# Expert gate phase: transposing the picked indices during the expert rows, and sharing the one-hot building between ScalarE and VectorE

A Trainium2 kernel in raw Bass, reviewed for correctness before it was run.

## The reference

~~~python
import math
import jax, jax.numpy as jnp
from jax import lax
import numpy as np
D_MODEL = 1024
BATCH = 1
SEQ = 256
DEPTH = 2
MIX_WIDTH = D_MODEL
GROUP_WIDTH = MIX_WIDTH // 4
HEAD_DIM = 64
H_A = GROUP_WIDTH // HEAD_DIM
H_IDX = 4
D_IDX = 64
TOPK_MAX = 256
H_B = GROUP_WIDTH // HEAD_DIM
MLA_Q_RANK = 256
MLA_KV_RANK = 128
MLA_NOPE = 64
MLA_ROPE = 32
MLA_V = 64
ROPE_THETA = 10000.0
H_C = GROUP_WIDTH // HEAD_DIM
S5_GROUP_CH = 16
S5_GROUPS = GROUP_WIDTH // S5_GROUP_CH
S5_STATE = 64
REL_BUCKETS = 32
REL_MAX_DIST = 128
PEER_HEADS = 8
PEER_KEYS = 128
PEER_N = PEER_KEYS * PEER_KEYS
PEER_DKEY = 256
PEER_TOPK = 16
PEER_CHUNK = 128
Q_BLOCK = 128
EPS = 1e-6
IN_SIZES = (H_A * HEAD_DIM, H_A * HEAD_DIM, H_A * HEAD_DIM,
            H_IDX * D_IDX, D_IDX, H_IDX,
            MLA_Q_RANK, MLA_KV_RANK, MLA_ROPE,
            H_C * HEAD_DIM, H_C * HEAD_DIM, H_C * HEAD_DIM, H_C,
            GROUP_WIDTH)
IN_WIDTH = sum(IN_SIZES)
kernel_name = "hybrid_dsa_mla_fox_s5_peer_block"
def rmsnorm(x, g):
    xf = x.astype(jnp.float32)
    y = xf * lax.rsqrt(jnp.mean(xf * xf, axis=-1, keepdims=True) + EPS)
    return (y * g.astype(jnp.float32)).astype(x.dtype)
def rel_bucket(n):
    max_exact = REL_BUCKETS // 2
    n = jnp.maximum(n, 0)
    nf = jnp.maximum(n, 1).astype(jnp.float32)
    log_ratio = jnp.log(nf / max_exact) / math.log(REL_MAX_DIST / max_exact)
    large = max_exact + (log_ratio * (REL_BUCKETS - max_exact)).astype(jnp.int32)
    return jnp.where(n < max_exact, n, jnp.minimum(large, REL_BUCKETS - 1))
def rope(x, pos):
    half = x.shape[-1] // 2
    freqs = ROPE_THETA ** (-jnp.arange(half, dtype=jnp.float32) / half)
    ang = pos.astype(jnp.float32)[..., None] * freqs
    cos, sin = jnp.cos(ang)[:, :, None, :], jnp.sin(ang)[:, :, None, :]
    x1, x2 = x[..., :half], x[..., half:]
    return jnp.concatenate([x1 * cos - x2 * sin, x1 * sin + x2 * cos], axis=-1).astype(x.dtype)
def blocked_causal_attention(q, k, v, scale, bias_fn=None):
    S = q.shape[1]
    outs = []
    for i in range(S // Q_BLOCK):
        q0, q1 = i * Q_BLOCK, (i + 1) * Q_BLOCK
        logits = jnp.einsum('bqhd,bkhd->bhqk', q[:, q0:q1], k[:, :q1]).astype(jnp.float32) * scale
        if bias_fn is not None:
            logits = logits + bias_fn(q0, q1)
        causal = (q0 + jnp.arange(Q_BLOCK))[:, None] >= jnp.arange(q1)[None, :]
        logits = jnp.where(causal, logits, -jnp.inf)
        p = jax.nn.softmax(logits, axis=-1).astype(v.dtype)
        outs.append(jnp.einsum('bhqk,bkhd->bqhd', p, v[:, :q1]))
    return jnp.concatenate(outs, axis=1)
def dsa_attention(q, k, v, q_idx, k_idx, w_idx, positions, rel_bias):
    S = q.shape[1]
    topk = min(TOPK_MAX, S // 4)
    scale = HEAD_DIM ** -0.5
    gather = jax.vmap(lambda table, idx: table[idx])
    outs = []
    for i in range(S // Q_BLOCK):
        q0, q1 = i * Q_BLOCK, (i + 1) * Q_BLOCK
        kk = min(topk, q1)
        tq = q0 + jnp.arange(Q_BLOCK)
        causal = tq[:, None] >= jnp.arange(q1)[None, :]
        dots = jnp.einsum('bqhd,bkd->bqhk', q_idx[:, q0:q1], k_idx[:, :q1])
        score = jnp.einsum('bqh,bqhk->bqk', w_idx[:, q0:q1], jax.nn.relu(dots)).astype(jnp.float32)
        score = jnp.where(causal, score, -jnp.inf)
        _, sel = lax.top_k(score, kk)
        valid = sel <= tq[None, :, None]
        k_sel = gather(k, sel)
        v_sel = gather(v, sel)
        dist = positions[:, q0:q1, None] - gather(positions, sel)
        bias = jnp.swapaxes(rel_bias[rel_bucket(dist)], -1, -2)
        logits = (jnp.einsum('bqhd,bqkhd->bqhk', q[:, q0:q1], k_sel).astype(jnp.float32) * scale
                  + bias.astype(jnp.float32))
        logits = jnp.where(valid[:, :, None, :], logits, -jnp.inf)
        p = jax.nn.softmax(logits, axis=-1).astype(v.dtype)
        outs.append(jnp.einsum('bqhk,bqkhd->bqhd', p, v_sel))
    return jnp.concatenate(outs, axis=1)
def mla_attention(cq, ckv, kr, q_norm_g, kv_norm_g, w_uq, w_ukv, positions):
    B, S, _ = cq.shape
    q = (rmsnorm(cq, q_norm_g) @ w_uq).reshape(B, S, H_B, MLA_NOPE + MLA_ROPE)
    kv = (rmsnorm(ckv, kv_norm_g) @ w_ukv).reshape(B, S, H_B, MLA_NOPE + MLA_V)
    q = jnp.concatenate([q[..., :MLA_NOPE], rope(q[..., MLA_NOPE:], positions)], axis=-1)
    k_rope = jnp.broadcast_to(rope(kr[:, :, None, :], positions), (B, S, H_B, MLA_ROPE))
    k = jnp.concatenate([kv[..., :MLA_NOPE], k_rope], axis=-1)
    v = kv[..., MLA_NOPE:]
    return blocked_causal_attention(q, k, v, (MLA_NOPE + MLA_ROPE) ** -0.5)
def forgetting_attention(q, k, v, f_logit, b_f):
    log_f = jax.nn.log_sigmoid(f_logit.astype(jnp.float32) + b_f.astype(jnp.float32))
    cum = jnp.swapaxes(jnp.cumsum(log_f, axis=1), 1, 2)
    def bias_fn(q0, q1):
        return cum[:, :, q0:q1, None] - cum[:, :, None, :q1]
    return blocked_causal_attention(q, k, v, HEAD_DIM ** -0.5, bias_fn)
def _complex_scan_combine(e1, e2):
    a1r, a1i, b1r, b1i = e1
    a2r, a2i, b2r, b2i = e2
    return (a2r * a1r - a2i * a1i,
            a2r * a1i + a2i * a1r,
            a2r * b1r - a2i * b1i + b2r,
            a2r * b1i + a2i * b1r + b2i)
def s5_layer(u, A_re, A_im, log_dt, B_re, B_im, C_re, C_im, D, w_glu, b_glu):
    Bsz, S, _ = u.shape
    f32 = jnp.float32
    u32 = u.astype(f32)
    ug = u32.reshape(Bsz, S, S5_GROUPS, S5_GROUP_CH)
    lam_re, lam_im = A_re.astype(f32), A_im.astype(f32)
    dt = jnp.exp(log_dt.astype(f32))[:, None]
    mag = jnp.exp(lam_re * dt)
    a_re, a_im = mag * jnp.cos(lam_im * dt), mag * jnp.sin(lam_im * dt)
    den = lam_re * lam_re + lam_im * lam_im
    coef_re = ((a_re - 1.0) * lam_re + a_im * lam_im) / den
    coef_im = (a_im * lam_re - (a_re - 1.0) * lam_im) / den
    Br, Bi = B_re.astype(f32), B_im.astype(f32)
    bb_re = coef_re[..., None] * Br - coef_im[..., None] * Bi
    bb_im = coef_re[..., None] * Bi + coef_im[..., None] * Br
    bu_re = jnp.einsum('bsgh,gph->bsgp', ug, bb_re)
    bu_im = jnp.einsum('bsgh,gph->bsgp', ug, bb_im)
    elems = (jnp.broadcast_to(a_re, bu_re.shape), jnp.broadcast_to(a_im, bu_im.shape), bu_re, bu_im)
    _, _, x_re, x_im = lax.associative_scan(_complex_scan_combine, elems, axis=1)
    y = (jnp.einsum('bsgp,ghp->bsgh', x_re, C_re.astype(f32))
         - jnp.einsum('bsgp,ghp->bsgh', x_im, C_im.astype(f32)))
    y = y.reshape(Bsz, S, GROUP_WIDTH) + D.astype(f32) * u32
    g = jax.nn.gelu(y)
    out = g * jax.nn.sigmoid(g @ w_glu.astype(f32) + b_glu.astype(f32))
    return out.astype(u.dtype)
def hybrid_mixer(h, positions, rel_bias, w_in, mla_q_norm_g, mla_kv_norm_g, mla_w_uq, mla_w_ukv,
                 fox_b_f, s5_A_re, s5_A_im, s5_log_dt, s5_B_re, s5_B_im, s5_C_re, s5_C_im, s5_D,
                 s5_w_glu, s5_b_glu, group_norm_g, w_out):
    B, S, _ = h.shape
    proj = h @ w_in
    cuts = [int(v) for v in np.cumsum(IN_SIZES)[:-1]]
    (a_q, a_k, a_v, i_q, i_k, i_w, b_cq, b_ckv, b_kr,
     c_q, c_k, c_v, c_f, d_u) = jnp.split(proj, cuts, axis=-1)
    def heads(t, n):
        return t.reshape(B, S, n, -1)
    y_a = dsa_attention(heads(a_q, H_A), heads(a_k, H_A), heads(a_v, H_A),
                        heads(i_q, H_IDX), i_k, i_w, positions, rel_bias)
    y_b = mla_attention(b_cq, b_ckv, b_kr, mla_q_norm_g, mla_kv_norm_g, mla_w_uq, mla_w_ukv, positions)
    y_c = forgetting_attention(heads(c_q, H_C), heads(c_k, H_C), heads(c_v, H_C), c_f, fox_b_f)
    y_d = s5_layer(d_u, s5_A_re, s5_A_im, s5_log_dt, s5_B_re, s5_B_im, s5_C_re, s5_C_im, s5_D,
                   s5_w_glu, s5_b_glu)
    groups = jnp.stack([y_a.reshape(B, S, GROUP_WIDTH), y_b.reshape(B, S, GROUP_WIDTH),
                        y_c.reshape(B, S, GROUP_WIDTH), y_d], axis=2)
    groups = rmsnorm(groups, group_norm_g.reshape(4, GROUP_WIDTH))
    return groups.reshape(B, S, MIX_WIDTH) @ w_out
def peer_ffn(h, w_q, sk1, sk2, u_tab, v_tab):
    B, S, Dm = h.shape
    t = h.reshape(-1, Dm)
    T = t.shape[0]
    q = (t @ w_q).reshape(T, PEER_HEADS, 2, PEER_DKEY // 2)
    s1 = jnp.einsum('thd,kd->thk', q[:, :, 0], sk1).astype(jnp.float32)
    s2 = jnp.einsum('thd,kd->thk', q[:, :, 1], sk2).astype(jnp.float32)
    v1, i1 = lax.top_k(s1, PEER_TOPK)
    v2, i2 = lax.top_k(s2, PEER_TOPK)
    cand = (v1[..., :, None] + v2[..., None, :]).reshape(T, PEER_HEADS, PEER_TOPK * PEER_TOPK)
    vc, ic = lax.top_k(cand, PEER_TOPK)
    expert = (jnp.take_along_axis(i1, ic // PEER_TOPK, axis=-1) * PEER_KEYS
              + jnp.take_along_axis(i2, ic % PEER_TOPK, axis=-1))
    gate = jax.nn.softmax(vc, axis=-1)
    def chunk(args):
        tc, ec, gc = args
        a = jnp.einsum('td,thkd->thk', tc, u_tab[ec]).astype(jnp.float32)
        w = (gc * jax.nn.gelu(a)).astype(tc.dtype)
        return jnp.einsum('thk,thkd->td', w, v_tab[ec])
    n_chunks = T // PEER_CHUNK
    y = lax.map(chunk, (t.reshape(n_chunks, PEER_CHUNK, Dm),
                        expert.reshape(n_chunks, PEER_CHUNK, PEER_HEADS, PEER_TOPK),
                        gate.reshape(n_chunks, PEER_CHUNK, PEER_HEADS, PEER_TOPK)))
    return y.reshape(B, S, Dm)
def setup_inputs(seed: int = 0) -> dict:
    key = jax.random.key(seed)
    keys = jax.random.split(key, 40)
    counter = [0]
    f32 = jnp.float32
    def nk():
        k = keys[counter[0]]
        counter[0] += 1
        return k
    def nrm(shape, scale):
        return jax.random.normal(nk(), shape, f32) * scale
    def gain(shape):
        return 1.0 + nrm(shape, 0.05)
    L = DEPTH
    x = nrm((BATCH, SEQ, D_MODEL), 1.0)
    c = nrm((BATCH, D_MODEL), 1.0)
    offs = jax.random.randint(nk(), (BATCH, 1), 0, 1024, dtype=jnp.int32)
    positions = offs + jnp.arange(SEQ, dtype=jnp.int32)[None, :]
    rel_bias = nrm((REL_BUCKETS, H_A), 0.5)
    ada_w = nrm((L, D_MODEL, 6 * D_MODEL), 0.5 * D_MODEL ** -0.5)
    ada_b = nrm((L, 6 * D_MODEL), 0.01)
    norm1_g = gain((L, D_MODEL))
    w_in = nrm((L, D_MODEL, IN_WIDTH), D_MODEL ** -0.5)
    mla_q_norm_g = gain((L, MLA_Q_RANK))
    mla_kv_norm_g = gain((L, MLA_KV_RANK))
    mla_w_uq = nrm((L, MLA_Q_RANK, H_B * (MLA_NOPE + MLA_ROPE)), MLA_Q_RANK ** -0.5)
    mla_w_ukv = nrm((L, MLA_KV_RANK, H_B * (MLA_NOPE + MLA_V)), MLA_KV_RANK ** -0.5)
    fox_b_f = jax.random.uniform(nk(), (L, H_C), f32, 1.0, 4.0)
    s5_A_re = -0.5 + nrm((L, S5_GROUPS, S5_STATE), 0.01)
    s5_A_im = jnp.pi * jnp.arange(S5_STATE, dtype=f32) + nrm((L, S5_GROUPS, S5_STATE), 0.01)
    s5_log_dt = jax.random.uniform(nk(), (L, S5_GROUPS), f32, math.log(1e-3), math.log(1e-1))
    s5_B_re = nrm((L, S5_GROUPS, S5_STATE, S5_GROUP_CH), S5_GROUP_CH ** -0.5)
    s5_B_im = nrm((L, S5_GROUPS, S5_STATE, S5_GROUP_CH), S5_GROUP_CH ** -0.5)
    s5_C_re = nrm((L, S5_GROUPS, S5_GROUP_CH, S5_STATE), S5_STATE ** -0.5)
    s5_C_im = nrm((L, S5_GROUPS, S5_GROUP_CH, S5_STATE), S5_STATE ** -0.5)
    s5_D = nrm((L, GROUP_WIDTH), 1.0)
    s5_w_glu = nrm((L, GROUP_WIDTH, GROUP_WIDTH), GROUP_WIDTH ** -0.5)
    s5_b_glu = nrm((L, GROUP_WIDTH), 0.01)
    group_norm_g = gain((L, MIX_WIDTH))
    w_out = nrm((L, MIX_WIDTH, D_MODEL), MIX_WIDTH ** -0.5)
    norm2_g = gain((L, D_MODEL))
    peer_w_q = nrm((L, D_MODEL, PEER_HEADS * PEER_DKEY), D_MODEL ** -0.5)
    peer_subkeys1 = nrm((L, PEER_KEYS, PEER_DKEY // 2), (PEER_DKEY // 2) ** -0.5)
    peer_subkeys2 = nrm((L, PEER_KEYS, PEER_DKEY // 2), (PEER_DKEY // 2) ** -0.5)
    peer_u = nrm((L, PEER_N, D_MODEL), D_MODEL ** -0.5)
    peer_v = nrm((L, PEER_N, D_MODEL), 1.0)
    final_g = gain((D_MODEL,))
    return {"x": x, "c": c, "positions": positions, "rel_bias": rel_bias,
            "ada_w": ada_w, "ada_b": ada_b, "norm1_g": norm1_g, "w_in": w_in,
            "mla_q_norm_g": mla_q_norm_g, "mla_kv_norm_g": mla_kv_norm_g,
            "mla_w_uq": mla_w_uq, "mla_w_ukv": mla_w_ukv, "fox_b_f": fox_b_f,
            "s5_A_re": s5_A_re, "s5_A_im": s5_A_im, "s5_log_dt": s5_log_dt,
            "s5_B_re": s5_B_re, "s5_B_im": s5_B_im, "s5_C_re": s5_C_re, "s5_C_im": s5_C_im,
            "s5_D": s5_D, "s5_w_glu": s5_w_glu, "s5_b_glu": s5_b_glu,
            "group_norm_g": group_norm_g, "w_out": w_out, "norm2_g": norm2_g,
            "peer_w_q": peer_w_q, "peer_subkeys1": peer_subkeys1, "peer_subkeys2": peer_subkeys2,
            "peer_u": peer_u, "peer_v": peer_v, "final_g": final_g}
def reference(x, c, positions, rel_bias, ada_w, ada_b, norm1_g, w_in, mla_q_norm_g, mla_kv_norm_g,
              mla_w_uq, mla_w_ukv, fox_b_f, s5_A_re, s5_A_im, s5_log_dt, s5_B_re, s5_B_im,
              s5_C_re, s5_C_im, s5_D, s5_w_glu, s5_b_glu, group_norm_g, w_out, norm2_g,
              peer_w_q, peer_subkeys1, peer_subkeys2, peer_u, peer_v, final_g):
    for l in range(DEPTH):
        mod = jax.nn.silu(c) @ ada_w[l] + ada_b[l]
        sh1, sc1, g1, sh2, sc2, g2 = jnp.split(mod[:, None, :], 6, axis=-1)
        h = rmsnorm(x, norm1_g[l]) * (1.0 + sc1) + sh1
        x = x + g1 * hybrid_mixer(h, positions, rel_bias, w_in[l], mla_q_norm_g[l], mla_kv_norm_g[l],
                                  mla_w_uq[l], mla_w_ukv[l], fox_b_f[l], s5_A_re[l], s5_A_im[l],
                                  s5_log_dt[l], s5_B_re[l], s5_B_im[l], s5_C_re[l], s5_C_im[l],
                                  s5_D[l], s5_w_glu[l], s5_b_glu[l], group_norm_g[l], w_out[l])
        h = rmsnorm(x, norm2_g[l]) * (1.0 + sc2) + sh2
        x = x + g2 * peer_ffn(h, peer_w_q[l], peer_subkeys1[l], peer_subkeys2[l], peer_u[l], peer_v[l])
    return rmsnorm(x, final_g)
_drawn_inputs = setup_inputs
def setup_inputs(seed=0):
    import zlib
    import numpy as np
    out = dict(_drawn_inputs(seed))
    spreads = {}
    factors = {'mla_q_norm_g': 2.748, 's5_A_re': 8.0, 's5_b_glu': 5.42}
    for name, (base, spread) in spreads.items():
        noise = np.random.default_rng([zlib.crc32(name.encode()), seed]).standard_normal(out[name].shape)
        drawn = base * np.exp(spread * noise) if base else spread * noise
        out[name] = __import__('jax').numpy.asarray(drawn.astype(out[name].dtype))
    for name, factor in factors.items():
        out[name] = (out[name] * factor).astype(out[name].dtype)
    return out
~~~

## The kernel before

This version passed the check below.

Parts that the change does not touch are left out, as marked.

~~~python
from contextlib import ExitStack
import numpy as np
import concourse.bass as bass
from concourse import mybir
F32 = mybir.dt.float32
F32R = mybir.dt.float32r
I32 = mybir.dt.int32
U32 = mybir.dt.uint32
ALU = mybir.AluOpType
ACT = mybir.ActivationFunctionType
AX_X = mybir.AxisListType.X
P = 128
DEPTH = 2
D = 1024
KT = D // P
T = 256
TT = T // P
GW = 256
HEADS = 4
HD = 64
KV_RANK = 128
NOPE = 64
ROPE = 32
EPS = 1e-6
TOPK = 64
BUCKETS = 32
MAX_DIST = 128
NS5 = 8
C5 = 32
PH = 8
PK = 16
KEYS = 128
BIG = 1.0e30
TAKEN = -3.0e38
BLOCK = KT * P
RING = 4
SPLIT = 4
IN_NAMES = ["a_q", "a_k", "a_v", "i_q", "i_k", "i_w", "b_cq", "b_ckv", "b_kr", "c_q", "c_k", "c_v", "c_f", "d_u"]
IN_SIZES = [GW, GW, GW, HEADS * HD, HD, HEADS, GW, KV_RANK, ROPE, GW, GW, GW, HEADS, GW]
IN_AT = dict(zip(IN_NAMES, [(int(e - s), int(e)) for e, s in zip(np.cumsum(IN_SIZES), IN_SIZES)]))
PERM = [0, 2, 1, 3]
MIX_BLOCKS = ["du0", "du1", "iq0", "iq1", "ik", "B0", "aq0", "aq1", "ak0", "ak1", "B1", "av0", "av1",
              "cq0", "cq1", "ckv", "kr", "fq0", "fq1", "fk0", "fk1", "fv0", "fv1", "UQ", "UKV"]
ADA = 6 * KT
PQ = 2 * PH
MIX = len(MIX_BLOCKS) + KT
LAYER_BLOCKS = MIX + PQ + 2 * KEYS
N_MAIN = ADA + DEPTH * LAYER_BLOCKS
N_BLOCKS = N_MAIN + (DEPTH - 1) * ADA
EARLY = PQ + KEYS + SPLIT
LATE = KEYS - SPLIT
REGIONS = [("ss1", "act")]
REGIONS += [(n, "act") for n in ["du0", "du1", "iq0", "iq1", "ik", "aq0", "aq1", "ak0", "ak1", "av0", "av1", "iwcf",
                                 "cq0", "cq1", "ckv", "krA", "krB", "fq0", "ssq", "sskv", "fq1", "fk0", "fk1", "fv0", "fv1",
                                 "fcum"]]
REGIONS += [(f"qB{h}", "dve") for h in range(HEADS)] + [(f"kB{h}", "act") for h in range(HEADS)]
REGIONS += [("vB0", "act"), ("vB1", "act")]
REGIONS += [("y5_0", "dve"), ("y5_1", "dve"), ("glu0", "act"), ("glu1", "act"), ("ss5", "act")]
REGIONS += [(f"yt{n}", "act") for n in range(6)]
REGIONS += [(f"out{m}", "dve") for m in range(KT)] + [("ss2", "act")]
for _h in range(PH + 1):
    REGIONS += [(f"pq{_h}_{w}", "act") for w in range(2) if _h < PH]
    REGIONS += [(f"sc{_h - 1}_{i}", "act") for i in range(TT) if _h]
REGIONS += [(f"tr{i}", "act") for i in range(3 * TT)]
N_REG = len(REGIONS)
REG_POS = {n: i for i, (n, _) in enumerate(REGIONS)}
PER_TAKER = {w: sum(t == w for _, t in REGIONS) for w in ("act", "dve")}
def taken_count(layer, name):
    i = REG_POS[name]
    w = REGIONS[i][1]
    return w, layer * PER_TAKER[w] + sum(t == w for _, t in REGIONS[:i + 1])
def columns(sizes):
    at, out = 0, {}
    for name, n in sizes:
        out[name] = (at, at + n)
        at += n
    return out, at
CONST_AT, N_CONST = columns([("ident", P), ("ones", P), ("iota", P),
                             ("freq", 3), ("phase", 3), ("mul", 3), ("thr", BUCKETS - 1), ("neghalf", TT)])
MIXC_AT, N_MIXC = columns([("utri", TT * T), ("causal", P + T), ("time", T)])
SMALL_AT, N_SMALL = columns([("n1g", KT), ("n2g", KT), ("adab", ADA), ("qg", 2), ("kvg", 1), ("gng", KT), ("lre", NS5),
                             ("lim", NS5), ("ldt", NS5), ("D", 2), ("bglu", 2), ("iwcf", KT * 8), ("bf", HEADS),
                             ("sk1", P), ("sk2", P)])
VEC_AT, N_VEC = columns([("c", KT), ("fg", KT), ("rel", BUCKETS * HEADS)])
INV2PI = float(np.float32(1 / (2 * np.pi)))
TWOPI = 6.283185
PI = 3.1415925
MAGIC = 12582912.0
# ... lines 89 to 120 left out
def build(nc, stream, s5w, consts, mixc, small, vec, pos, x_in, out):
    with ExitStack() as ctx:
        def sb(name, shape, dt=F32):
            return ctx.enter_context(nc.sbuf_tensor(name, shape, dt))
        def sem(name):
            return ctx.enter_context(nc.semaphore(name))
        base = (nc.sbuf_base + 31) // 32 * 32
        ctx.enter_context(nc.sbuf_tensor("slab", [P, 20480], F32))
        def at_byte(name, at, shape, dt=F32):
            return nc.alloc_sbuf_tensor_at(name, [P] + shape, dt, offset=base + at, align_bytes=32)
        KB = 1024
        ring = at_byte("ring", 0, [RING, BLOCK])
        split_hi = at_byte("split_hi", 16 * KB, [SPLIT, BLOCK], F32R)
        split_lo = at_byte("split_lo", 32 * KB, [SPLIT, BLOCK], F32R)
        tables = at_byte("tables", 16 * KB, [HEADS * (P + T) + 3 * T])
        KM = at_byte("KM", 26 * KB, [N_MIXC])
        s5raw = at_byte("s5raw", 32 * KB, [1024])
        hT = at_byte("hT", 48 * KB, [KT, T])
        h_hi = at_byte("h_hi", 48 * KB, [KT, T], F32R)
        w_hi = at_byte("w_hi", 48 * KB, [SPLIT, T], F32R)
        w_lo = at_byte("w_lo", 52 * KB, [SPLIT, T], F32R)
        stage = at_byte("stage", 56 * KB, [2048])
        h_lo = at_byte("h_lo", 56 * KB, [KT, T], F32R)
        hots = [at_byte("hots0", 56 * KB, [2, 8, P]), at_byte("hots1", 72 * KB, [2, 8, P])]
        ada_ring = at_byte("ada_ring", 56 * KB, [2, BLOCK])
        pick = at_byte("pick", 64 * KB, [3, T])
        res = at_byte("res", 67 * KB, [TT, 3, P])
        ada_acc = at_byte("ada_acc", 64 * KB, [BLOCK])
        zeros = at_byte("zeros", 70 * KB, [P])
        ynT = hT
        t5 = tables[:, 0:HEADS * (P + T)].rearrange("p (q s) -> p q s", q=HEADS)
        rope = tables[:, HEADS * (P + T):].rearrange("p (r t) -> p r t", r=3)
        xT = sb("xT", [P, KT, T])
        grid = sb("grid", [P, KEYS * T])
        K = sb("K", [P, N_CONST])
        S = sb("S", [P, DEPTH, N_SMALL])
        V = sb("V", [P, N_VEC])
        mod2 = sb("mod2", [P, DEPTH, ADA])
        tiny = sb("tiny", [P, 216])
        def g(at, *shape):
            n = int(np.prod(shape))
            v = grid[:, at:at + n]
# ... lines 163 to 262 left out
        FIRST = BUCKETS - 1 - 4 * (ADA // KT)
# ... lines 264 to 275 left out
        bank = ctx.enter_context(nc.psum_tensor("bank", [P, 8, 512], F32))
# ... lines 277 to 297 left out
        logits_ready, logits_taken, max_ready, probs_ready = (sem(n) for n in ("logits_ready", "logits_taken", "max_ready", "probs_ready"))
        pt_ready, pt_taken, pv_done, pv_taken = sem("pt_ready"), sem("pt_taken"), sem("pv_done"), sem("pv_taken")
        yss_ready, yrs_ready, yn_ready = sem("yss_ready"), sem("yrs_ready"), sem("yn_ready")
        kr_ready = sem("kr_ready")
        gate_max, gate_exp, picked, pick_ready = sem("gate_max"), sem("gate_exp"), sem("picked"), sem("pick_ready")
        a_ready, gelu_done = sem("a_ready"), sem("gelu_done")
        hot_ready, hot_used, g_ready, w_ready = sem("hot_ready"), sem("hot_used"), sem("g_ready"), sem("w_ready")
        x_done = sem("x_done")
        out_ready, out_stored = sem("out_ready"), sem("out_stored")
        dve_step, act_step, zero_ready = sem("dve_step"), sem("act_step"), sem("zero_ready")
        dist_ready, ge_ready, diag_ready, bucket_added, t5_ready = (sem(n) for n in ("dist_ready", "ge_ready", "diag_ready", "bucket_added", "t5_ready"))
        hotA = [t[:, 0, :, :] for t in hots]
        hotB = [t[:, 1, :, :] for t in hots]
        spilled, mixc_in, tables_in = (sem(n) for n in ("spilled", "mixc_in", "tables_in"))
        ada_used, ada_scaled, ada_columns = (sem(n) for n in ("ada_used", "ada_scaled", "ada_columns"))
        ada_filled = [sem(f"ada_filled{i}") for i in range(2)]
        hi_ready, lo_ready, h_split = sem("hi_ready"), sem("lo_ready"), sem("h_split")
        vhi_ready, v_ready, v_used = sem("vhi_ready"), sem("v_ready"), sem("v_used")
        hot_eq = sem("hot_eq")
        spill = nc.dram_tensor("spill", (P, HEADS * (P + T) + 3 * T), F32).ap()
        block = ctx.enter_context(nc.Block())
        def mix_at(l):
            return ADA + l * LAYER_BLOCKS
        def early_at(l):
            return mix_at(l) + MIX
        @block.sync
        def _(sp):
            sp.dma_start(V[:, :], vec).then_inc(vec_in, 16)
            for s in range(RING):
                sp.dma_start(ring[:, s, :], stream[s]).then_inc(slot_filled[s], 16)
                if s == 1:
                    sp.dma_start(K[:, :], consts).then_inc(const_in, 16)
                    sp.dma_start(posi, pos).then_inc(pos_in, 16)
                    sp.dma_start(S[:, :, :], small).then_inc(small_in, 16)
            sp.dma_start(KM[:, :], mixc).then_inc(mixc_in, 16)
            sp.dma_start(xT[:, :, :], x_in).then_inc(x_loaded, 16)
            def fetch(n, s):
                return sp.dma_start(ring[:, s, :], stream[bass.ds(n, 1)].rearrange("o p c -> (o p) c")).then_inc(slot_filled[s], 16)
            def segment(first, count, used, base):
                turns = count // RING
# ... lines 338 to 345 left out
            for l in range(DEPTH):
# ... lines 347 to 354 left out
                with sp.Fori(0, ADA // KT, 1) as i:
                    for j in range(20):
                        sp.wait_ge(v_ready, i * 20 + (l * KEYS + SPLIT + j + 1))
                        fetch(i * 20 + (late + RING + j), (late + RING + j) % RING)
                        if j in ada_turns:
# ... lines 360 to 368 left out
        def _(pool):
            gp = nc.gpsimd
            for l in range(DEPTH):
# ... lines 372 to 389 left out
                with pool.Fori(0, T // 16, 1) as i:
                    for j in range(2):
                        pool.wait_ge(hot_eq, i * 2 + (q0 + j + 1))
                        gp.tensor_tensor(hotA[j], hotA[j], pick[:, 2, bass.ds(i * 16 + 8 * j, 8)].unsqueeze(2).broadcast_to([P, 8, P]),
                                         ALU.mult).then_inc(hot_ready, 1)
                if l + 1 < DEPTH:
                    with pool.Fori(0, ADA // KT, 1) as i:
                        for k in range(KT):
# ... lines 398 to 407 left out
                            pool.wait_ge(ada_used, i * KT + (ADA + k + 1))
        def out_rows(act, l, n, take):
            grp, i = n // 2, n % 2
            kt0 = [4, 2, 0][grp]
            if n == 0:
                act.wait_ge(region_filled, l * N_REG + REG_POS["fv1"] + 1)
            t = take(l, f"yt{n}")
            for k in range(2):
# ... lines 416 to 419 left out
        def _(act):
            steps = [0]
            def link(ins):
                steps[0] += 1
                ins.then_inc(act_step, 1)
                act.wait_ge(act_step, steps[0])
            def take(l, name):
                p = l * N_REG + REG_POS[name]
                act.wait_ge(region_filled, p + 1)
# ... lines 429 to 463 left out
            for l in range(DEPTH):
# ... lines 465 to 495 left out
                for i in range(2):
                    nc.scalar.activation(av[:, :, i * P:i * P + P], take(l, f"av{i}").rearrange("p (a b) -> p a b", a=TT),
                                         ACT.Copy).then_inc(act_taken, 1)
                copy(l, "iwcf", grid[:, 5632:5648])
                for i in range(TT):
# ... lines 501 to 506 left out
                copy(l, "ckv", ckv)
                link_waits = taken_count(l, "ckv")[1]
                act.wait_ge(act_taken, link_waits)
                nc.scalar.activation(sqB[:, 0:2, :], cq, ACT.Square)
                nc.scalar.activation(sqB[:, 2, :], ckv, ACT.Square).then_inc(sqB_ready, 1)
                for n, dst in (("krA", krA), ("krB", krB)):
                    nc.scalar.activation(dst[64:P], take(l, n)[64:P], ACT.Copy).then_inc(act_taken, 1)
                copy(l, "fq0", fq[:, 0, :], HD ** -0.5)
                root(l, "ssq", GW, rstdB[:, 0, :])
# ... lines 516 to 518 left out
                act.wait_ge(f_abs, l + 1)
                nc.scalar.activation(lf, azf, ACT.Exp, scale=-1.0).then_inc(f_exp, 1)
                act.wait_ge(f_exp, l + 1)
                nc.scalar.activation(lf, lf, ACT.Ln, bias=1.0).then_inc(f_log, 1)
                copy(l, "fk1", fk[:, 1, :])
                for i in range(2):
                    nc.scalar.activation(fv[:, :, i * P:i * P + P], take(l, f"fv{i}").rearrange("p (a b) -> p a b", a=TT),
                                         ACT.Copy).then_inc(act_taken, 1)
                copy(l, "fcum", cumf)
                act.wait_ge(im_ready, l + 1)
                for h in range(HEADS):
                    nc.scalar.activation(kB[0:NOPE, h, :], take(l, f"kB{h}")[0:NOPE], ACT.Copy).then_inc(act_taken, 1)
                for i in range(TT):
                    copy(l, f"vB{i}", vB[:, i, :])
                for i in range(2):
                    act.wait_ge(dve_taken, taken_count(l, f"y5_{i}")[1])
                    nc.scalar.activation(g5[:, i, :], y5[:, i, :], ACT.Gelu_apprx_tanh).then_inc(g5_ready, 1)
                for i in range(2):
# ... lines 537 to 539 left out
                for n in range(6):
# ... lines 541 to 548 left out
                    for b in range(2):
                        act.wait_ge(pt_ready, (6 * l + n) * 2 + b + 1)
                        j = n % 2 + 1
                        nc.scalar.activation(pT[:, 2 * b:2 * b + 2, 0:j, :], turned((n + 1) % 2)[:, 2 * b:2 * b + 2, 0:j, :],
                                             ACT.Copy).then_inc(pt_taken, 1)
                    if n:
                        out_rows(act, l, n - 1, take)
# ... lines 556 to 560 left out
                for m in range(KT):
                    act.wait_ge(dve_taken, taken_count(l, f"out{m}")[1])
                    nc.scalar.activation(sq[:, m, :], xT[:, m, :], ACT.Square).then_inc(sq_ready, 1)
                e0 = early_at(l)
                if l == 0:
                    act.wait_ge(spilled, 16)
                def high(n, i=0, turn=0):
                    act.wait_ge(slot_filled[(e0 + n) % RING], i * (16 * turn // RING) + 16 * ((e0 + n) // RING + 1))
                    nc.scalar.activation(split_hi[:, n % SPLIT, :], ring[:, (e0 + n) % RING, :], ACT.Copy).then_inc(hi_ready, 1)
                for n in range(SPLIT - 1):
                    high(n)
                root(l, "ss2", D, rstd)
                for k in range(KT):
                    act.wait_ge(xr_ready, 2 * KT * l + KT + k + 1)
                    nc.scalar.activation(sq[:, k, :], sq[:, k, :], ACT.Identity, bias=mod2[:, l, 3 * KT + k:3 * KT + k + 1],
                                         scale=sc2[:, k:k + 1]).then_inc(h_ready, 1)
                high(SPLIT - 1)
                for h in range(PH + 1):
# ... lines 579 to 583 left out
                        if h:
                            copy(l, f"sc{h - 1}_{i}", scores[:, i * PH + h - 1, :])
                first = KEYS // 2 * l
                def gelus(i):
                    for j in range(4):
                        act.wait_ge(a_ready, i * 4 + (first + j + 1))
                        for w in range(2):
                            high(PQ + 2 * j + w + SPLIT, i, 8)
                        nc.scalar.activation(grid[:, bass.ds(i * (8 * T) + j * 2 * T, 2 * T)], bank[:, j, :],
                                             ACT.Gelu_apprx_tanh).then_inc(gelu_done, 1)
                with act.Fori(0, 9, 1) as i:
                    gelus(i)
                for i in range(TT):
                    act.wait_ge(gate_max, TT * l + i + 1)
                    nc.scalar.activation(vc[:, i, :, :], vc[:, i, :, :], ACT.Exp).then_inc(gate_exp, 1)
                with act.Fori(9, 12, 1) as i:
                    gelus(i)
                act.wait_ge(picked, TT * (l + 1))
                with act.Fori(12, 16, 1) as i:
                    gelus(i)
                for i in range(TT):
                    for r in range(3):
                        nc.scalar.activation(pick[:, r, i * P:i * P + P], take(l, f"tr{3 * i + r}")[:, 0:P], ACT.Copy)\
                            .then_inc(act_taken, 1)
                act.wait_ge(w_ready, T // 4 * (l + 1))
                late = e0 + EARLY
                for j in range(SPLIT):
                    nc.scalar.activation(w_hi[:, j, :], grid[:, j * T:j * T + T], ACT.Copy).then_inc(vhi_ready, 1)
                with act.Fori(0, LATE // SPLIT, 1) as i:
                    for j in range(SPLIT):
                        s = (late + j) % RING
                        act.wait_ge(slot_filled[s], i * 16 + 16 * ((late + j) // RING + 1))
                        act.wait_ge(v_used, i * SPLIT + (l * KEYS + j + 1))
                        nc.scalar.activation(split_hi[:, j, :], ring[:, s, :], ACT.Copy)
                        nc.scalar.activation(w_hi[:, j, :], grid[:, bass.ds(i * (SPLIT * T) + (SPLIT + j) * T, T)], ACT.Copy)\
                            .then_inc(vhi_ready, 1)
            squares(x_done, DEPTH - 1)
            act.wait_ge(region_filled, DEPTH * N_REG + 1)
            nc.scalar.activation(rstd, bank[:, 0, 0:T], ACT.Sqrt, bias=epst[:, 0:1], scale=1.0 / D).then_inc(act_taken, 1)
        @block.vector
        def _(dve):
            v = nc.vector
            steps = [0]
            def link(ins):
                steps[0] += 1
                ins.then_inc(dve_step, 1)
                dve.wait_ge(dve_step, steps[0])
            def take(l, name):
                p = l * N_REG + REG_POS[name]
                dve.wait_ge(region_filled, p + 1)
                return region(p)
            v.memset(epst, EPS)
# ... lines 636 to 651 left out
            def reached(b, slot):
                v.tensor_scalar(ge[:, slot, :], dist, K[:, bass.ds(b + thr, 1)], None, ALU.is_ge).then_inc(ge_ready, 1)
            for b in range(FIRST):
                reached(b, b)
# ... lines 656 to 694 left out
            for l in range(DEPTH):
# ... lines 696 to 699 left out
                def normed(l, which):
                    dve.wait_ge(act_taken, taken_count(l, which)[1])
                    link(v.reciprocal(rstd, rstd))
                    for k in range(KT):
# ... lines 704 to 837 left out
                for i in range(2):
                    v.scalar_tensor_tensor(y5[:, i, :], du[:, i, :], sm("D")[:, i:i + 1], take(l, f"y5_{i}"), ALU.mult, ALU.add)\
                        .then_inc(dve_taken, 1)
                dve.wait_ge(act_taken, taken_count(l, "glu1")[1])
                link(v.tensor_tensor(o5, g5, sg5, ALU.mult))
                v.tensor_tensor(sg5, o5, o5, ALU.mult).then_inc(sq5_ready, 1)
                dve.wait_ge(act_taken, taken_count(l, "ss5")[1])
                link(v.reciprocal(rstd, rstd))
                for i in range(2):
# ... lines 847 to 865 left out
                def outputs(n):
# ... lines 867 to 872 left out
                    if n >= 2:
                        dve.wait_ge(region_filled, l * N_REG + REG_POS[f"yt{n - 2}"] + 1)
                    v.tensor_tensor(y3, bank[:, 6 + i, 0:GW].rearrange("p (h d) -> p h d", h=HEADS),
                                    rs[:, 4 * i:4 * i + 4].unsqueeze(2).broadcast_to([P, HEADS, HD]), ALU.mult)\
                        .then_inc(pv_taken, 1)
                    dve.wait_ge(pv_taken, u + 1)
                    v.tensor_tensor_reduce(wk[:, 0:GW], yrow[:, i, :], yrow[:, i, :], 1.0 / GW, EPS, ALU.mult, ALU.add,
                                           yss[:, i:i + 1]).then_inc(yss_ready, 1)
# ... lines 881 to 887 left out
                for m in range(KT):
                    v.scalar_tensor_tensor(xT[:, m, :], take(l, f"out{m}"), mod2[:, l, 2 * KT + m:2 * KT + m + 1], xT[:, m, :],
                                           ALU.mult, ALU.add).then_inc(dve_taken, 1)
                dve.wait_ge(dve_taken, taken_count(l, f"out{KT - 1}")[1])
                normed(l, "ss2")
                for k in range(KT):
# ... lines 894 to 897 left out
                for i in range(TT):
                    for h in range(PH):
                        if i == 0:
                            dve.wait_ge(act_taken, taken_count(l, f"sc{h}_1")[1])
                        for w in range(2):
                            s = scores[:, i * PH + h, w * P:w * P + P]
# ... lines 904 to 925 left out
                        .then_inc(gate_max, 1)
                    hot = onehot.rearrange("p (h k j) -> p h k j", h=PH, k=PK)
                    hot3 = onehot.rearrange("p (n j) -> p n j", j=PK)
                    for w in range(2):
                        link(v.tensor_tensor(hot3, icf[:, w, :, :].rearrange("p h k -> p (h k)").unsqueeze(2).broadcast_to([P, P, PK]),
                                             iota[:, 0:PK].unsqueeze(1).broadcast_to([P, P, PK]), ALU.is_equal))
                        for h in range(PH):
                            last = v.tensor_tensor(hot[:, h, :, :], hot[:, h, :, :],
                                                   idxf[:, h, w, :].unsqueeze(1).broadcast_to([P, PK, PK]), ALU.mult)
                        link(last)
                        link(v.tensor_reduce(res[:, i, w, :], hot3, AX_X, ALU.add))
                for i in range(TT):
                    dve.wait_ge(gate_exp, TT * l + i + 1)
                    link(v.tensor_reduce(gsum, vc[:, i, :, :], AX_X, ALU.add))
                    link(v.reciprocal(gsum, gsum))
                    v.tensor_tensor(res[:, i, 2, :].rearrange("p (h k) -> p h k", h=PH), vc[:, i, :, :],
                                    gsum.unsqueeze(2).broadcast_to([P, PH, PK]), ALU.mult).then_inc(picked, 1)
                    dve.wait_ge(picked, TT * l + i + 1)
                dve.wait_ge(act_taken, taken_count(l, f"tr{3 * TT - 1}")[1])
                dve.wait_ge(gelu_done, KEYS // 2 * (l + 1))
                g3 = grid[:, :].rearrange("p (a t) -> p a t", a=KEYS)
                def one_hots(n, j):
                    def of(row):
                        return pick[:, row, bass.ds(n * 8, 8)].unsqueeze(2).broadcast_to([P, 8, P])
                    lanes = iota.unsqueeze(1).broadcast_to([P, 8, P])
                    v.tensor_tensor(hotB[j], lanes, of(1), ALU.is_equal)
                    v.tensor_tensor(hotA[j], lanes, of(0), ALU.is_equal).then_inc(hot_eq, 1)
                def weigh(t, b):
                    gw = g3[:, :, bass.ds(t, 4)]
                    v.tensor_tensor(gw, gw, bank[:, b, :].rearrange("p (t a) -> p a t", t=4), ALU.mult).then_inc(w_ready, 1)
                quads = T // 4
                q0 = quads * l
                one_hots(0, 0)
                one_hots(1, 1)
                with dve.Fori(0, quads // 4 - 1, 1) as i:
                    for j in range(4):
                        dve.wait_ge(g_ready, i * 4 + (q0 + j + 1))
                        weigh(i * 16 + 4 * j, j)
                        if j % 2:
                            one_hots(i * 2 + (2 + j // 2), j // 2)
                for n in range(quads - 4, quads):
                    dve.wait_ge(g_ready, q0 + n + 1)
                    weigh(4 * n, n % 4)
                dve.wait_ge(w_ready, quads * (l + 1))
                late = early_at(l) + EARLY
                for j in range(SPLIT):
                    dve.wait_ge(vhi_ready, l * KEYS + j + 1)
                    v.tensor_tensor(w_lo[:, j, :], grid[:, j * T:j * T + T], w_hi[:, j, :].bitcast(F32), ALU.subtract).then_inc(v_ready, 1)
                def lows():
                    with dve.Fori(0, LATE // SPLIT, 1) as i:
                        for j in range(SPLIT):
                            dve.wait_ge(vhi_ready, i * SPLIT + (l * KEYS + SPLIT + j + 1))
                            v.tensor_tensor(split_lo[:, j, :], ring[:, (late + j) % RING, :], split_hi[:, j, :].bitcast(F32), ALU.subtract)
                            v.tensor_tensor(w_lo[:, j, :], grid[:, bass.ds(i * (SPLIT * T) + (SPLIT + j) * T, T)],
                                            w_hi[:, j, :].bitcast(F32), ALU.subtract).then_inc(v_ready, 1)
                lows()
                if l + 1 < DEPTH:
                    add_biases(l + 1, 0)
                dve.wait_ge(v_used, (l + 1) * KEYS)
                for m in range(KT):
                    v.scalar_tensor_tensor(xT[:, m, :], bank[:, 4 + m // 2, (m % 2) * T:(m % 2) * T + T],
# ... lines 987 to 995 left out
        def _(pe):
# ... lines 997 to 1004 left out
            def load():
# ... lines 1006 to 1008 left out
                return ring[:, n % RING, :].rearrange("p (k c) -> p k c", k=KT)
            def free_region(l, name):
                p = l * N_REG + REG_POS[name]
                if p >= 2:
# ... lines 1013 to 1021 left out
            def sums_of(l, name, src, n, squares=None):
                r = free_region(l, name)
                for k in range(n):
# ... lines 1025 to 1027 left out
                    if k == 0 and n > 1:
                        free_block(last)
                last.then_inc(region_filled, 1)
            def ada_sums(b, i, acc):
                for m in range(KT):
# ... lines 1033 to 1053 left out
            for l in range(DEPTH):
# ... lines 1055 to 1060 left out
                def transposed(name):
                    b = load()
                    r = free_region(l, name)
                    for k in range(KT):
                        last = mm(r, b[:, k, :], hT[:, k, :], start=(k == 0), stop=(k == KT - 1))
                        if k == 0:
                            free_block(last)
                    last.then_inc(region_filled, 1)
                    to_free[0] += 1
                def by_rows(name):
# ... lines 1071 to 1180 left out
                for m in range(2):
                    r = free_region(l, f"glu{m}")
                    for k in range(2):
                        last = mm(r, wglu[:, k, m * P:m * P + P], g5[:, k, :], start=(k == 0), stop=(k == 1))
                    last.then_inc(region_filled, 1)
                pe.wait_ge(sq5_ready, l + 1)
                sums_of(l, "ss5", sg5, 2)
                def logits(n):
                    grp, i = n // 2, n % 2
                    u = 6 * l + n
                    if n == 0:
                        pe.wait_ge(act_taken, taken_count(l, "fk1")[1])
                        pe.wait_ge(relu_ready, TT * (l + 1))
                    if n == 1:
# ... lines 1195 to 1197 left out
                    if n == 2:
                        pe.wait_ge(act_taken, taken_count(l, "kB3")[1])
                        pe.wait_ge(dve_taken, taken_count(l, "qB3")[1])
                        pe.wait_ge(kr_ready, l + 1)
                    qo, ko = [(lambda h: half(fq[:, h // 2, :], h), lambda h: half(fk[:, h // 2, :], h)),
# ... lines 1203 to 1205 left out
                def weighted(n):
# ... lines 1207 to 1215 left out
                    for q in range(HEADS):
# ... lines 1217 to 1219 left out
                        if q == 0 and u >= 2:
                            pe.wait_ge(pv_taken, u - 1)
                        for j in range(i + 1):
                            last = mm(bank[:, 6 + i, h * HD:h * HD + HD], pT[:, q, j, :], val[:, j, h * HD:h * HD + HD],
                                      start=(j == 0), stop=(j == i))
                    last.then_inc(pv_done, 1)
                def turn(n):
# ... lines 1227 to 1229 left out
                    for k in range(2):
                        last = nc.tensor.transpose(r[:, k * P:k * P + P], yrow[:, n % 2, k * P:k * P + P], ident)
                    last.then_inc(region_filled, 1)
                for n in range(7):
                    if n < 6:
# ... lines 1235 to 1239 left out
                turn(5)
                pe.wait_ge(act_taken, taken_count(l, "yt5")[1])
                for m in range(KT):
                    b = load()
                    r = free_region(l, f"out{m}")
                    for k in range(KT):
                        last = mm(r, b[:, k, :], ynT[:, k, :], start=(k == 0), stop=(k == KT - 1))
                        if k == 0:
                            free_block(last)
                    last.then_inc(region_filled, 1)
                    to_free[0] += 1
                sums_of(l, "ss2", sq, KT, 2 * KT * l + KT)
                sk = [small_of(l, "sk1"), small_of(l, "sk2")]
                def exact(dst, hi, lo, x_hi, x_lo, start, stop, group=True):
                    mm(dst, hi, x_hi, start=start, stop=False, skip_group_check=not group)
                    mm(dst, hi, x_lo, start=False, stop=False, skip_group_check=not group)
                    return mm(dst, lo, x_hi, start=False, stop=stop, skip_group_check=not group)
                def times_h(dst, s, first=False):
                    hi, lo = [t[:, s, :].rearrange("p (k c) -> p k c", k=KT) for t in (split_hi, split_lo)]
                    for k in range(KT):
# ... lines 1260 to 1263 left out
                def keys(h):
                    pe.wait_ge(act_taken, taken_count(l, f"pq{h}_1")[1])
                    for i in range(TT):
                        r = free_region(l, f"sc{h}_{i}")
                        for w in range(2):
                            last = mm(r[:, w * P:w * P + P], qT[:, 2 * (h % 2) + w, i * P:i * P + P], sk[w], start=True, stop=True)
                        last.then_inc(region_filled, 1)
                for h in range(PH + 1):
                    for w in range(2):
                        if h < PH:
                            pe.wait_ge(lo_ready, l * EARLY + 2 * h + w + 1)
                            times_h(free_region(l, f"pq{h}_{w}"), (2 * h + w) % SPLIT, first=(h + w == 0)).then_inc(region_filled, 1)
                    if h:
                        keys(h - 1)
                pe.wait_ge(act_taken, taken_count(l, f"sc{PH - 1}_1")[1])
                pairs = KEYS // 2 * l
                def expert_rows(i, first_turn):
                    for j in range(8):
                        pe.wait_ge(lo_ready, i * 8 + (l * EARLY + PQ + j + 1))
                        if j % 2 == 0 and not first_turn:
                            pe.wait_ge(gelu_done, i * 4 + (pairs + j // 2 - 3))
                        last = times_h(bank[:, j // 2, (j % 2) * T:(j % 2) * T + T], (PQ + j) % SPLIT)
                        if j % 2:
                            last.then_inc(a_ready, 1)
                expert_rows(0, True)
                with pe.Fori(1, KEYS // 8, 1) as i:
                    expert_rows(i, False)
                pe.wait_ge(gelu_done, KEYS // 2 * (l + 1))
                for i in range(TT):
                    pe.wait_ge(picked, TT * l + i + 1)
                    for r3 in range(3):
                        r = free_region(l, f"tr{3 * i + r3}")
                        nc.tensor.transpose(r[:, 0:P], res[:, i, r3, :], ident).then_inc(region_filled, 1)
                quads = T // 4
                q0 = quads * l
                pe.wait_ge(act_taken, taken_count(l, f"tr{3 * TT - 1}")[1])
                def gate_grids(i, j, first_turn):
                    pe.wait_ge(hot_ready, i * 2 + (T // 8 * l + j // 2 + 1))
                    if not first_turn:
                        pe.wait_ge(w_ready, i * 4 + (q0 + j - 3))
                    for t in range(4):
                        s = 4 * (j % 2) + t
                        last = mm(bank[:, j, t * P:t * P + P], hotB[j // 2][:, s, :], hotA[j // 2][:, s, :], start=True, stop=True)
                    last.then_inc(g_ready, 1)
                for j in range(4):
                    gate_grids(0, j, True)
                with pe.Fori(1, quads // 4, 1) as i:
                    for j in range(4):
                        gate_grids(i, j, False)
                pe.wait_ge(pv_taken, 6 * (l + 1))
                pe.wait_ge(w_ready, quads * (l + 1))
                pe.wait_ge(lo_ready, (l + 1) * EARLY)
                for b4 in range(4):
                    for hf in range(2):
                        mm(bank[:, 4 + b4, hf * T:hf * T + T], zeros[:, :], xT[:, 0, :], start=(hf == 0), stop=False,
                           skip_group_check=True)
                def output_rows(i, n, a0):
                    for j in range(n):
                        s = (a0 + j) % SPLIT
                        pe.wait_ge(v_ready, i * n + (l * KEYS + a0 + j + 1))
                        for m in range(KT):
                            c = slice(m * P, m * P + P)
                            last = exact(bank[:, 4 + m // 2, (m % 2) * T:(m % 2) * T + T], split_hi[:, s, c], split_lo[:, s, c],
                                         w_hi[:, s, :], w_lo[:, s, :], False, False, group=False)
                        last.then_inc(v_used, 1)
                if l + 1 < DEPTH:
                    with pe.Fori(0, ADA // KT, 1) as i:
                        output_rows(i, 20, 0)
# ... lines 1332 to 1339 left out
            for k in range(KT):
                pe.wait_ge(sq_ready, 2 * KT * DEPTH + k + 1)
                last = mm(bank[:, 0, 0:T], ones, sq[:, k, :], start=(k == 0), stop=(k == KT - 1))
            last.then_inc(region_filled, 1)
def column_block(w):
    return w.reshape(KT, P, P).transpose(1, 0, 2).reshape(P, BLOCK)
# ... lines 1346 to 1424 left out
def kernel(**inputs):
# ... lines 1426 to 1445 left out
    args = [nc.dram_tensor(n, a.shape, mybir.dt.from_np(a.dtype), kind="ExternalInput").ap() for n, a in arrays.items()]
    args.append(nc.dram_tensor("y_out", (P, KT, T), F32, kind="ExternalOutput").ap())
# ... lines 1448 to 1452 left out
~~~

## The change

The change shortens the serial stretch between the expert activations and the gate grids. The six transposes of `res` move into the expert loop and land in PSUM banks 6 and 7. ScalarE copies them to `pick` two turns before the gelus end, so VectorE can build its first row one-hot early in a buffer that does not overlap `h_lo`. ScalarE also takes over the column one-hots as `relu(1 - |pick - iota|)`, leaving VectorE only the row one-hots and the weighing.

~~~diff
--- before.py
+++ after.py
@@ -60,9 +60,8 @@
 REGIONS += [(f"out{m}", "dve") for m in range(KT)] + [("ss2", "act")]
 for _h in range(PH + 1):
     REGIONS += [(f"pq{_h}_{w}", "act") for w in range(2) if _h < PH]
     REGIONS += [(f"sc{_h - 1}_{i}", "act") for i in range(TT) if _h]
-REGIONS += [(f"tr{i}", "act") for i in range(3 * TT)]
 N_REG = len(REGIONS)
 REG_POS = {n: i for i, (n, _) in enumerate(REGIONS)}
 PER_TAKER = {w: sum(t == w for _, t in REGIONS) for w in ("act", "dve")}
 def taken_count(layer, name):
@@ -140,9 +139,9 @@
         w_hi = at_byte("w_hi", 48 * KB, [SPLIT, T], F32R)
         w_lo = at_byte("w_lo", 52 * KB, [SPLIT, T], F32R)
         stage = at_byte("stage", 56 * KB, [2048])
         h_lo = at_byte("h_lo", 56 * KB, [KT, T], F32R)
-        hots = [at_byte("hots0", 56 * KB, [2, 8, P]), at_byte("hots1", 72 * KB, [2, 8, P])]
+        hots = [at_byte("hots0", 72 * KB, [2, 8, P]), at_byte("hots1", 56 * KB, [2, 8, P])]
         ada_ring = at_byte("ada_ring", 56 * KB, [2, BLOCK])
         pick = at_byte("pick", 64 * KB, [3, T])
         res = at_byte("res", 67 * KB, [TT, 3, P])
         ada_acc = at_byte("ada_acc", 64 * KB, [BLOCK])
@@ -312,9 +311,9 @@
         ada_used, ada_scaled, ada_columns = (sem(n) for n in ("ada_used", "ada_scaled", "ada_columns"))
         ada_filled = [sem(f"ada_filled{i}") for i in range(2)]
         hi_ready, lo_ready, h_split = sem("hi_ready"), sem("lo_ready"), sem("h_split")
         vhi_ready, v_ready, v_used = sem("vhi_ready"), sem("v_ready"), sem("v_used")
-        hot_eq = sem("hot_eq")
+        hot_eq, hot_step, column_ready, turned_picks = (sem(n) for n in ("hot_eq", "hot_step", "column_ready", "turned_picks"))
         spill = nc.dram_tensor("spill", (P, HEADS * (P + T) + 3 * T), F32).ap()
         block = ctx.enter_context(nc.Block())
         def mix_at(l):
             return ADA + l * LAYER_BLOCKS
@@ -598,14 +597,29 @@
                     nc.scalar.activation(vc[:, i, :, :], vc[:, i, :, :], ACT.Exp).then_inc(gate_exp, 1)
                 with act.Fori(9, 12, 1) as i:
                     gelus(i)
                 act.wait_ge(picked, TT * (l + 1))
-                with act.Fori(12, 16, 1) as i:
+                with act.Fori(12, 14, 1) as i:
                     gelus(i)
+                act.wait_ge(turned_picks, l + 1)
                 for i in range(TT):
-                    for r in range(3):
-                        nc.scalar.activation(pick[:, r, i * P:i * P + P], take(l, f"tr{3 * i + r}")[:, 0:P], ACT.Copy)\
-                            .then_inc(act_taken, 1)
+                    nc.scalar.activation(pick[:, :, i * P:i * P + P], bank[:, 6 + i, 0:3 * P].rearrange("p (r t) -> p r t", r=3),
+                                         ACT.Copy).then_inc(pick_ready, 1)
+                with act.Fori(14, 16, 1) as i:
+                    gelus(i)
+                def column_hots(n, j):
+                    for t in range(8):
+                        last = nc.scalar.activation(hotB[j][:, t, :], iota, ACT.Abs, scale=-1.0, bias=pick[:, 1, bass.ds(n * 8 + t, 1)])
+                    last.then_inc(hot_step, 1)
+                    act.wait_ge(hot_step, n + (T // 8 * l + 1))
+                    nc.scalar.activation(hotB[j], hotB[j], ACT.Relu, scale=-1.0, bias=1.0).then_inc(column_ready, 1)
+                act.wait_ge(pick_ready, TT * (l + 1))
+                for n in range(2):
+                    column_hots(n, n)
+                with act.Fori(0, T // 16 - 1, 1) as i:
+                    for j in range(2):
+                        act.wait_ge(g_ready, i * 4 + (T // 4 * l + 2 * j + 2))
+                        column_hots(i * 2 + (2 + j), j)
                 act.wait_ge(w_ready, T // 4 * (l + 1))
                 late = e0 + EARLY
                 for j in range(SPLIT):
                     nc.scalar.activation(w_hi[:, j, :], grid[:, j * T:j * T + T], ACT.Copy).then_inc(vhi_ready, 1)
@@ -940,23 +954,20 @@
                     link(v.reciprocal(gsum, gsum))
                     v.tensor_tensor(res[:, i, 2, :].rearrange("p (h k) -> p h k", h=PH), vc[:, i, :, :],
                                     gsum.unsqueeze(2).broadcast_to([P, PH, PK]), ALU.mult).then_inc(picked, 1)
                     dve.wait_ge(picked, TT * l + i + 1)
-                dve.wait_ge(act_taken, taken_count(l, f"tr{3 * TT - 1}")[1])
-                dve.wait_ge(gelu_done, KEYS // 2 * (l + 1))
+                dve.wait_ge(pick_ready, TT * (l + 1))
                 g3 = grid[:, :].rearrange("p (a t) -> p a t", a=KEYS)
                 def one_hots(n, j):
-                    def of(row):
-                        return pick[:, row, bass.ds(n * 8, 8)].unsqueeze(2).broadcast_to([P, 8, P])
-                    lanes = iota.unsqueeze(1).broadcast_to([P, 8, P])
-                    v.tensor_tensor(hotB[j], lanes, of(1), ALU.is_equal)
-                    v.tensor_tensor(hotA[j], lanes, of(0), ALU.is_equal).then_inc(hot_eq, 1)
+                    v.tensor_tensor(hotA[j], iota.unsqueeze(1).broadcast_to([P, 8, P]),
+                                    pick[:, 0, bass.ds(n * 8, 8)].unsqueeze(2).broadcast_to([P, 8, P]), ALU.is_equal).then_inc(hot_eq, 1)
                 def weigh(t, b):
                     gw = g3[:, :, bass.ds(t, 4)]
                     v.tensor_tensor(gw, gw, bank[:, b, :].rearrange("p (t a) -> p a t", t=4), ALU.mult).then_inc(w_ready, 1)
                 quads = T // 4
                 q0 = quads * l
                 one_hots(0, 0)
+                dve.wait_ge(gelu_done, KEYS // 2 * (l + 1))
                 one_hots(1, 1)
                 with dve.Fori(0, quads // 4 - 1, 1) as i:
                     for j in range(4):
                         dve.wait_ge(g_ready, i * 4 + (q0 + j + 1))
@@ -1285,21 +1296,24 @@
                         last = times_h(bank[:, j // 2, (j % 2) * T:(j % 2) * T + T], (PQ + j) % SPLIT)
                         if j % 2:
                             last.then_inc(a_ready, 1)
                 expert_rows(0, True)
-                with pe.Fori(1, KEYS // 8, 1) as i:
+                with pe.Fori(1, 13, 1) as i:
+                    expert_rows(i, False)
+                pe.wait_ge(pv_taken, 6 * (l + 1))
+                pe.wait_ge(picked, TT * (l + 1))
+                for i in range(TT):
+                    for r3 in range(3):
+                        last = nc.tensor.transpose(bank[:, 6 + i, r3 * P:r3 * P + P], res[:, i, r3, :], ident)
+                last.then_inc(turned_picks, 1)
+                with pe.Fori(13, KEYS // 8, 1) as i:
                     expert_rows(i, False)
                 pe.wait_ge(gelu_done, KEYS // 2 * (l + 1))
-                for i in range(TT):
-                    pe.wait_ge(picked, TT * l + i + 1)
-                    for r3 in range(3):
-                        r = free_region(l, f"tr{3 * i + r3}")
-                        nc.tensor.transpose(r[:, 0:P], res[:, i, r3, :], ident).then_inc(region_filled, 1)
                 quads = T // 4
                 q0 = quads * l
-                pe.wait_ge(act_taken, taken_count(l, f"tr{3 * TT - 1}")[1])
                 def gate_grids(i, j, first_turn):
                     pe.wait_ge(hot_ready, i * 2 + (T // 8 * l + j // 2 + 1))
+                    pe.wait_ge(column_ready, i * 2 + (T // 8 * l + j // 2 + 1))
                     if not first_turn:
                         pe.wait_ge(w_ready, i * 4 + (q0 + j - 3))
                     for t in range(4):
                         s = 4 * (j % 2) + t
@@ -1309,9 +1323,8 @@
                     gate_grids(0, j, True)
                 with pe.Fori(1, quads // 4, 1) as i:
                     for j in range(4):
                         gate_grids(i, j, False)
-                pe.wait_ge(pv_taken, 6 * (l + 1))
                 pe.wait_ge(w_ready, quads * (l + 1))
                 pe.wait_ge(lo_ready, (l + 1) * EARLY)
                 for b4 in range(4):
                     for hf in range(2):
~~~

## The check

The check is the build for the chip, then a run in the instruction-level simulator with its race detector on. The run must end, and the outputs must be finite and agree with the reference within bounds. The ways it can end:

A. it passes
B. a data race: two accesses to the same memory (SBUF, PSUM or DRAM) that nothing orders, a PSUM bank conflict among them
C. a semaphore race: a wait that different increments can meet, or an increment or clear that is not ordered with a wait and can change what the wait sees
D. deadlock or hang: instructions wait on each other for ever, whether the build finds the cycle, the simulator stops, or the run times out
E. NaN or inf turns up in an output or on the way
F. wrong values: finite, but they differ from the reference by more than the check allows
G. a read of memory that was never written or still holds another tile's data, or an access out of bounds
H. the build refuses the kernel: no space, an operand or instruction that the hardware rules do not allow, or a check of the builder such as low-precision accumulation
I. the chip stops the program with an error

## The review, before the run

**One-hot buffers.** `hots0` is now at 72–80 KB and `hots1` at 56–64 KB, on top of `h_lo`.
- VectorE's early `one_hots(0, 0)` writes 72–76 KB, which no other visible `at_byte` tile covers.
- `one_hots(1, 1)` follows `dve.wait_ge(gelu_done, KEYS // 2 * (l + 1))`, so PE has finished with `h_lo`.
- ScalarE writes `hotB[1]` (60–64 KB) after `gelus(15)`. Its last wait there is `a_ready` 64 + `first`, the last expert matmul of the layer. Safe.

**Reuse of `hotB`.** Trip i of PE raises `g_ready` to 4i+2 after the last read of buffer 0, and to 4i+4 after buffer 1. ScalarE waits `i * 4 + (T // 4 * l + 2 * j + 2)`, exactly those values. Calls per layer are 2 + 15·2 = 32. PE's largest `column_ready` wait is 2·15 + 32l + 2 = 32(l+1). `hot_step` rises once per call, and its wait is n + 32l + 1. The eight Abs writes complete in order, and the wait on the last orders the in-place Relu.

**Banks 6 and 7.** The earlier owner is the weighted sum, read by VectorE. `pe.wait_ge(pv_taken, 6 * (l + 1))` now stands before the transposes. ScalarE reads only after `turned_picks`. PE's next write is the zero matmuls. They follow `column_ready` and `w_ready`, and both imply that `pick` was copied. Three 128-column transposes use 384 of the bank's 512 columns. Later starts clear written bits and not data, per "PSUM — Partial Sum Buffer" of the Trainium skill, so all three survive.

**`pick` and `res`.** PE reads `res` after `picked` TT(l+1). `pick` is written with two `pick_ready` increments per layer. VectorE and ScalarE both wait TT(l+1), and Pool follows through `hot_eq`. `ada_acc` overlaps both tiles. By the visible code, next-layer blocks are fetched after `v_ready`, which follows every weighing and so every bias read. The fill code itself is not shown.

**Grid scratch.** ScalarE still waits `picked` before turn 12, so the gelus overwrite no more live scratch than before.

**Deadlock.** PE stops after expert turns 0–12 for `picked`. That needs gate exponentials, which ScalarE issues after turn 8. Turn 12 of PE needs `gelu_done` 48, met by gelus 0–11. Gelus 12 need only PE's turn 12, and gelus 13 need PE's turn 13, after the transposes. ScalarE then waits `turned_picks`, already issued. PE turn 14 needs at most 56, met by gelus 13. In the gate loop the first two column sets wait for no `g_ready`, and each later one needs only an older `g_ready`. No cycle.

**Region bookkeeping.** `N_REG` falls from 95 to 89. Both are odd, so the two-slot parity of layer 1 is unchanged and the final region (178, was 190) stays even, matching `bank[:, 0, 0:T]`. The six `act_taken` and six `region_filled` increments vanish together with their positions. Layer 1's first region now waits on `sc7_0`; bank reuse after the gate phase is covered by `w_ready`.

**Numerics and layout.** An ACTIVATE computes `func(scale * in + bias)` ("ScalarE: Activation LUTs" of the Trainium skill), so Abs gives |pick − iota| over exact small integers. Relu(1 − that) is exactly 1 or 0. `rearrange("p (r t) -> p r t", r=3)` matches the order of the transposes. All 1024 columns of each `hotB` are written before use.

**Least trusted place.** It is `bias=pick[:, 1, bass.ds(n * 8 + t, 1)]`, a [P,1] bias at a register-held offset on ScalarE. VectorE already takes a `bass.ds` scalar in `reached`, and ScalarE already takes dynamic outputs, but no visible line takes a dynamic bias or uses `ACT.Abs`. A refusal by the build would start here. A smaller doubt is a hidden user of `pick_ready` or of a `tr` region. The old code visibly orders `pick` by `act_taken`, so neither seems needed.

Chances: A 83, B 4, C 2, D 2, E 0.5, F 2, G 1, H 5, I 0.5.

Forecast: A.

## The result

The version passed the check.

## Why

The version built, ran to its end and agreed with the reference. No earlier try and no run with a part left out is shown. What each wait contributes is therefore read from the code, and every broken variant below is not run.

**PSUM banks for the early transposes.** The old transposes went through `free_region` after the full `gelu_done` wait. The new ones run between expert turns 12 and 13, while those turns use banks 0 to 3, and they write banks 6 and 7.
- `weighted` used these banks last, and VectorE read them. `pe.wait_ge(pv_taken, 6 * (l + 1))` moved ahead of the transposes with them. Left at its old place, it would have left those reads with no direct wait (not run).
- The later zero matmuls into the same banks come after `w_ready` and `column_ready`. Both follow the copies into `pick`.

**Two producers per one-hot buffer.** Before, VectorE wrote `hotB` and then `hotA`, and `hot_ready` from GpSimd covered both. Now ScalarE writes `hotB`, which `hot_ready` no longer covers. The added `pe.wait_ge(column_ready, ...)` restores the order.
- The counts meet: 2 + 15·2 = 32 calls per layer, and PE's largest wait is 2·15 + 32l + 2 = 32(l+1).
- Refills wait for `g_ready` at 4i+2 and 4i+4 above the layer's base, the values PE reaches after its last reads of buffer 0 and buffer 1.
- A slip such as `2 * j + 1` would let ScalarE overwrite `hotB` one quad early (not run).

**The swapped addresses.** `h_lo` fills 56 to 64 KB and is live until the last expert matmul. Only `hots0`, now at 72 to 80 KB, is written early. `one_hots(1, 1)` stands after `dve.wait_ge(gelu_done, KEYS // 2 * (l + 1))`. ScalarE's first `hotB[1]` write follows `gelus(15)`, which waits for the layer's last `a_ready`. Without the swap, the early `one_hots(0, 0)` would have written over `h_lo` while PE could still read it (not run).

**The new stop inside the expert loop.** ScalarE waits for `picked` before turn 12, and PE waits for it after its own turn 12.
- PE's turn 12 needs `gelu_done` up to 48, which turns 0 to 11 supply. The second half of that turn also needs `high` calls made in ScalarE's turn 12.
- `picked` needs `gate_exp`, which ScalarE issues after turn 8, and nothing from PE's later turns.
- ScalarE's wait on `turned_picks` stands after its turn 13. That turn consumes PE's turn 13, which already follows the transposes. No cycle closes.

**Counted regions.** Removing six `tr` entries takes `N_REG` from 95 to 89. Both are odd, and the final index moves from 190 to 178, both even. The final sum is written straight into `bank[:, 0, 0:T]` whatever its index, and an even index still matches that place. All users of those entries went together.

**Values.** `relu(1 - |pick - iota|)` is 1 at equal integers and 0 elsewhere. The waits on `pick_ready` and `hot_step` order ScalarE's own dependent instructions.

The pass also shows that the build accepts `bias=pick[:, 1, bass.ds(n * 8 + t, 1)]` with `ACT.Abs`. It does not show the margin of the error bound, any gain in time, or which waits are strictly needed.

## On a chip

The simulator pass leaves open whether Abs and Relu come out of a chip's activation tables exactly enough to give a clean 0 and 1. "ScalarE: Activation LUTs" of the Trainium skill says that results come from generated tables, with a budget of one unit in the last place for these two functions; an error of that size at a distance of 1 could leave a tiny nonzero entry. Nothing shown is a run on a chip.

## The review in hindsight

The forecast was right. The step that decided it was replacing general trust with counts: 32 `column_ready` increments against the largest wait of 32(l+1), `g_ready` at 4i+2 and 4i+4 for the two buffers, and `gelu_done` 48 for PE's turn 12. The address check was as useful, since it tied the swap of `hots0` and `hots1` to the life of `h_lo`.

The least trusted place, the dynamic `bias` on ScalarE, was a fair doubt. No visible line settled it, and the build did.

There are three small gaps. The one-hot paragraph calls `a_ready` the last wait of `gelus(15)`, although the `high` calls after it wait on `slot_filled`; the order it argues for holds all the same. The deadlock paragraph follows `gelu_done` and `a_ready` but not `lo_ready`. PE's turn 12 needs splits that `high` starts in ScalarE's turn 12, after the wait on `picked`. That chain is also free of cycles, because `picked` does not need PE's turn 12, but the review did not trace it. The numerics line also calls Relu's result "exactly 1 or 0" from the formula alone, although the tables behind Abs and Relu have an error budget on a chip.

## What to carry to other kernels

When the filling of one buffer is split between two engines, check that the consumer's waits cover each producer and that each producer is ordered after the consumer's last read, directly or through another engine's wait; count both over every trip.
When work moves earlier in a kernel, list what is still live at the new time in each byte range and PSUM bank it touches, and check that the waits which order it after those uses stand ahead of its new place.
When entries leave a numbered sequence, check the parity and totals that slot choice and waits derive from it.
An in-order engine can still need a wait between its own dependent instructions, as `hot_step` and `pick_ready` provide here.
